# A change to a kernel

A Trainium2 kernel in Tile. Each change is traced through the code before it is run; then its result is given, and at the end why.

## The inputs

From the reference program:

~~~python
D_MODEL = 1024
BATCH = 1
SEQ = 2048
DEPTH = 1
MIX_WIDTH = D_MODEL
GLA_HEADS = 4
GLA_DK = 64
GLA_DV = 128
GLA_QK = GLA_HEADS * GLA_DK
GLA_V = GLA_HEADS * GLA_DV
GLA_GATE_RANK = 16
GLA_GATE_NORM = 16.0
HGRN_HEADS = 4
HGRN_DF = 128
HGRN_DV = 128
HGRN_F = HGRN_HEADS * HGRN_DF
HGRN_V = HGRN_HEADS * HGRN_DV
D_FF = 4 * D_MODEL
CHUNK = 64
EPS = 1e-6
IN_SPLITS = (GLA_QK, GLA_QK, GLA_V, GLA_V, GLA_GATE_RANK, HGRN_F, HGRN_F, HGRN_V, HGRN_V)
IN_COLS = sum(IN_SPLITS)
kernel_name = "hybrid_gla_hgrn2_sandwich_block"
_drawn_inputs = setup_inputs
def setup_inputs(seed: int = 0) -> dict:
    key = jax.random.key(seed)
    ks = jax.random.split(key, 16)
    f32 = jnp.float32
    def nrm(k, shape, fan_in):
        return jax.random.normal(k, shape, f32) * (fan_in ** -0.5)
    def gain(k, shape):
        return 1.0 + 0.02 * jax.random.normal(k, shape, f32)
    return {
        "x": jax.random.normal(ks[0], (BATCH, SEQ, D_MODEL), f32),
        "w_in": nrm(ks[1], (DEPTH, D_MODEL, IN_COLS), D_MODEL),
        "w_gk_up": nrm(ks[2], (DEPTH, GLA_GATE_RANK, GLA_QK), GLA_GATE_RANK),
        "b_gk": 0.02 * jax.random.normal(ks[3], (DEPTH, GLA_QK), f32),
        "gla_norm_w": gain(ks[4], (DEPTH, GLA_V)),
        "hgrn_norm_w": gain(ks[5], (DEPTH, HGRN_V)),
        "hgrn_lower_bounds": 0.01 * jax.random.normal(ks[6], (DEPTH + 1, HGRN_F), f32),
        "w_out": nrm(ks[7], (DEPTH, MIX_WIDTH, D_MODEL), MIX_WIDTH),
        "pre_mix_norm": gain(ks[8], (DEPTH, D_MODEL)),
        "post_mix_norm": gain(ks[9], (DEPTH, D_MODEL)),
        "pre_mlp_norm": gain(ks[10], (DEPTH, D_MODEL)),
        "post_mlp_norm": gain(ks[11], (DEPTH, D_MODEL)),
        "w_up": nrm(ks[12], (DEPTH, D_MODEL, D_FF), D_MODEL),
        "w_down": nrm(ks[13], (DEPTH, D_FF, D_MODEL), D_FF),
    }
def setup_inputs(seed=0):
    import zlib
    import numpy as np
    out = dict(_drawn_inputs(seed))
    spreads = {}
    factors = {'b_gk': 8.0,
     'gla_norm_w': 74.749,
     'hgrn_norm_w': 70.787,
     'hgrn_lower_bounds': 56.634,
     'post_mix_norm': 10.173,
     'pre_mlp_norm': 41.018,
     'post_mlp_norm': 58.079}
    for name, (base, spread) in spreads.items():
        noise = np.random.default_rng([zlib.crc32(name.encode()), seed]).standard_normal(out[name].shape)
        drawn = base * np.exp(spread * noise) if base else spread * noise
        out[name] = __import__('jax').numpy.asarray(drawn.astype(out[name].dtype))
    for name, factor in factors.items():
        out[name] = (out[name] * factor).astype(out[name].dtype)
    return out
~~~

## The kernel

This version passes the check below. Lines that stand in the diff are not repeated here, as marked.

~~~python
from contextlib import ExitStack
import numpy as np
import concourse.bass as bass
from concourse import mybir
F32 = mybir.dt.float32
F32R = mybir.dt.float32r
I32 = mybir.dt.int32
AF = mybir.ActivationFunctionType
ALU = mybir.AluOpType
AX = mybir.AxisListType
PSUM = bass.MemoryType.PSUM
DRAM = bass.MemoryType.DRAM
P = 128
T = 2048
D = 1024
KT = D // P
FF = 4096
# ... lines 18 to 23 stand in the diff
GLA_SCALE = 1.0 / 16.0
GQ, GK, GV, GG, GLR, HQ, HF, HI, HG = 0, 256, 512, 1024, 1536, 1552, 2064, 2576, 3088
class Layer:
    def __init__(self, tc, io, consts, exact):
# ... lines 28 to 44 stand in the diff
        return hi, lo
    def mm3(self, out, a, b, i, n):
        mm = self.nc.tensor.matmul
# ... lines 48 to 258 stand in the diff
            nc.vector.tensor_max(flag, flag, f)
            nc.vector.tensor_scalar_mul(f, r[:, 0, :], -1.0)
            nc.vector.tensor_max(flag, flag, f)
            nc.vector.tensor_copy(r[:, 1, :], mid)
            nc.scalar.activation(r, r, AF.Exp, scale=scale)
            nc.vector.tensor_scalar(g, g, LIMIT / scale, -LIMIT / scale, ALU.min, ALU.max)
            e = self.ct()
            nc.scalar.activation(e, g, AF.Exp, scale=-scale)
# ... lines 267 to 329 stand in the diff
                for h in range(2):
                    rows = slice(64 * h, 64 * h + 64)
                    nc.tensor.matmul(U[rows, cols], kT[:, j * P + 64 * h:j * P + 64 * h + 64],
                                     v[:, j, h * P:(h + 1) * P], start=True, stop=True)
            else:
                nc.tensor.matmul(U[:, cols], kT[:, cols], v[:, j, i * P:(i + 1) * P], start=True, stop=True)
        S = self.S[si]
        St = self.ct()
        for j in range(NCH):
            cols = slice(j * P, (j + 1) * P)
            dst = St[:, (j + 1) * P:(j + 2) * P] if j < NCH - 1 else S
            if self.exact:
                if j == 0:
                    nc.vector.tensor_copy(St[:, cols], S)
                nc.vector.tensor_scalar_mul(dst, St[:, cols], r[:, 0, j:j + 1])
                nc.vector.tensor_add(dst, dst, U[:, cols])
            else:
                if j == 0:
                    nc.vector.tensor_scalar_mul(St[:, cols], S, r[:, 1, 0:1])
                nc.vector.tensor_add(dst, St[:, cols], U[:, cols])
                if j < NCH - 1:
                    nc.vector.tensor_scalar(dst, dst, r[:, 0, j:j + 1], r[:, 1, j + 1:j + 2], ALU.mult, ALU.mult)
                else:
# ... lines 353 to 417 stand in the diff
                st = self.ct()
                nc.scalar.activation(st, tr, AF.Copy)
                nc.sync.dma_start(
# ... lines 421 to 513 stand in the diff
    with ExitStack() as ctx:
        ent = ctx.enter_context
        cp = ent(tc.tile_pool(name="consts", bufs=1))
        dp = ent(tc.tile_pool(name="scratch", bufs=1, space=DRAM))
        c = {}
        def load(key, shape, dt=F32):
            c[key] = cp.tile(shape, dt, name=f"c_{key}")
            nc.sync.dma_start(c[key], io[key])
        def const(key, shape, val):
# ... lines 523 to 530 stand in the diff
        const("flag_b", [P, NCH], 0.0)
        const("fmin", [P, 1], 1.0)
# ... lines 533 to 540 stand in the diff
            nc.vector.tensor_scalar(w[:, NCH:2 * NCH], c["flag_b"], LIMIT, None, ALU.is_le)
            nc.vector.tensor_scalar(w[:, 2 * NCH:], c["fmin"], 2.0 ** -60, None, ALU.is_ge)
            cnt = cp.tile([P, 1], F32, name="fl_cnt")
            nc.vector.tensor_reduce(cnt, w, AX.X, ALU.add)
            tot = fps.tile([1, 1], F32, name="fl_tot")
            nc.tensor.matmul(tot, c["ones"][:, 0:1], cnt, start=True, stop=True)
            toti = cp.tile([1, 1], I32, name="fl_int")
            nc.vector.tensor_copy(toti, tot)
            good = P * (2 * NCH + 1)
# ... lines 550 to 557 stand in the diff
    out = {}
    x = a["x"].reshape(T, D)
    out["x"] = x
    out["xT"] = np.ascontiguousarray(x.T)
    out["w_in"] = a["w_in"][0]
    out["w_gk_up"] = a["w_gk_up"][0]
    out["b_gk"] = np.ascontiguousarray(a["b_gk"].reshape(2, P).T)
    out["norm_w"] = np.ascontiguousarray(
        np.concatenate([a["gla_norm_w"][0], a["hgrn_norm_w"][0]]).reshape(8, P).T)
    out["hgrn_lower_bounds"] = np.ascontiguousarray(a["hgrn_lower_bounds"].reshape(2, 4, P).transpose(2, 1, 0))
    out["w_out"] = a["w_out"][0]
    for k in ("pre_mix_norm", "pre_mlp_norm"):
        out[k] = np.ascontiguousarray(a[k].reshape(KT, P).T)
    for k in ("post_mix_norm", "post_mlp_norm"):
        out[k] = a[k].reshape(1, D)
# ... lines 573 to 584 stand in the diff
            m = (i // (2 * h) == j // (2 * h)) & (i % (2 * h) >= h) & (j % (2 * h) < h)
        else:
            m = i == j
        lm.append(np.tile(m.astype(np.int32), (1, NCH)))
    out["lmask"] = np.stack(lm)
    return out
def kernel(**inputs):
    import concourse.bacc as _bacc
    import concourse.tile as _tile
    from concourse.bass_utils import run_bass_kernel_spmd as _run
    nc = _bacc.Bacc("TRN2", target_bir_lowering=False, num_devices=1)
    arrays, io = {}, {}
    for name, a in _layout(inputs).items():
        arrays[f"in_{name}"] = a
        io[name] = nc.dram_tensor(f"in_{name}", a.shape, mybir.dt.from_np(a.dtype), kind="ExternalInput").ap()
    io["out"] = nc.dram_tensor("out_0", (T, D), F32, kind="ExternalOutput").ap()
    with _tile.TileContext(nc) as tc:
        build(tc, io)
    r = _run(nc, [arrays], core_ids=[0])
    return r.results[0]["out_0"].reshape(1, T, D)
~~~

## The check

Each version is built for the chip and then run in the instruction-level simulator with its race detector on. The run must end, and the outputs must be finite and agree with the reference within bounds. A version can fail by a data race, a semaphore race, a deadlock, NaN or inf, wrong values, a read of memory that it has not written, or a refusal by the build. The simulator fills memory that was never written with NaN and refuses most reads of bytes that still belong to an earlier tile. Tile gives a tile its slot at its first write; tiles of one tag take their slots in the order in which the code first writes them, while other ready work may be reordered; a deadlock over slots is found when the kernel is built.

## Change 1, to the kernel above

~~~diff
--- before.py
+++ after.py
@@ -18,6 +18,10 @@
 TB = 512
 NBLK = T // TB
 NCH = TB // P
+TM = 1024
+GF = 2
+NG = FF // P // GF
+WM = 528
 EPS = 1e-6
 LIMIT = 64.0
 LEVELS = (64, 32, 16, 8, 4, 2, 1, 0)
@@ -28,17 +32,40 @@
         self.tc, self.nc, self.io, self.c, self.exact = tc, tc.nc, io, consts, exact
         self.tag = "x" if exact else "f"
         self.n = 0
+    def run(self, h1d, h2d):
+        tc = self.tc
+        with ExitStack() as ctx:
+            self.sb = ctx.enter_context(tc.tile_pool(name=f"sb{self.tag}", bufs=1))
+            self.ps = ctx.enter_context(tc.tile_pool(name=f"ps{self.tag}", bufs=1, space=PSUM))
+            self.mixer(h1d, h2d)
+            self.mlp(h1d, h2d)
     def name(self, s):
         self.n += 1
         return f"{s}_{self.tag}{self.n}"
-    def t(self, pool, shape, tag, dt=F32, bufs=None):
-        kw = {} if bufs is None else {"bufs": bufs}
-        return pool.tile(shape, dt, tag=tag, name=self.name(tag), **kw)
-    def split(self, hi, lo, raw, gain=None):
-        nc = self.nc
+    SLOTS = {"act": 32, "ws": 4, "wsr": 2, "wm": 16, "wmr": 2, "wide": 8, "ct": 14}
+    def t(self, shape, tag, dt=F32, bufs=None):
+        n = self.SLOTS[tag] if bufs is None else bufs
+        if self.exact and tag in ("ct", "wmr"):
+            n -= 1
+        return self.sb.tile(shape, dt, tag=tag, name=self.name(tag), bufs=n)
+    def ct(self):
+        return self.t([P, TB], "ct")
+    def aslot(self):
+        return self.t([P, TB], "act", F32R)
+    def zp(self):
+        return self.ps.tile([P, TB], F32, tag="zp", name=self.name("zp"), bufs=4)
+    def at(self):
+        return self.ps.tile([P, TB], F32, tag="at", name=self.name("at"), bufs=4)
+    def static(self, key, shape):
+        tl = self.sb.tile(shape, F32, name=self.name(key), bufs=1)
+        self.nc.sync.dma_start(tl, self.io[key])
+        return tl
+    def split(self, hi, lo, raw, gain=None, eng=None):
+        nc = self.nc
+        eng = nc.vector if eng is None else eng
         if gain is None:
             nc.scalar.activation(hi, raw, AF.Copy)
-            nc.vector.tensor_sub(lo, raw, hi.bitcast(F32))
+            eng.tensor_sub(lo, raw, hi.bitcast(F32))
         else:
             nc.scalar.activation(hi, raw, AF.Copy, scale=gain)
             nc.vector.scalar_tensor_tensor(lo, raw, gain, hi.bitcast(F32), ALU.mult, ALU.subtract)
@@ -48,211 +75,208 @@
         mm(out, a[0], b[0], start=i == 0, stop=False)
         mm(out, a[0], b[1], start=False, stop=False)
         mm(out, a[1], b[0], start=False, stop=i == n - 1)
-    def rstd(self, pool, ss, width, n):
-        nc = self.nc
-        ms = self.t(pool, [P, n], "ms", bufs=4)
+    def rstd(self, ss, width, n):
+        nc = self.nc
+        ms = self.t([P, n], "ms", bufs=4)
         nc.vector.tensor_scalar(ms, ss, 1.0 / width, EPS, ALU.mult, ALU.add)
-        r = self.t(pool, [P, n], "rs", bufs=4)
+        r = self.t([P, n], "rs", bufs=8)
         nc.gpsimd.tensor_tensor(r, ms, self.c["neghalf"][:, :n], ALU.pow)
         return r
-    def sigmoid(self, out, e):
-        nc = self.nc
-        nc.vector.tensor_scalar_add(e, e, 1.0)
-        nc.vector.reciprocal(out, e)
+    def sigmoid(self, out, z):
+        nc = self.nc
+        nc.scalar.activation(out, z, AF.Exp, scale=-1.0)
+        nc.scalar.activation(out, out, AF.Ln, bias=1.0)
+        nc.scalar.activation(out, out, AF.Exp, scale=-1.0)
     def mixer(self, h1d, h2d):
-        tc, nc, io, c = self.tc, self.nc, self.io, self.c
-        with ExitStack() as ctx:
-            ent = ctx.enter_context
-            self.act = ent(tc.tile_pool(name=f"act{self.tag}", bufs=1))
-            self.wp = ent(tc.tile_pool(name=f"wp{self.tag}", bufs=1))
-            self.tp = ent(tc.tile_pool(name=f"tp{self.tag}", bufs=1))
-            self.sp = ent(tc.tile_pool(name=f"sp{self.tag}", bufs=1))
-            self.ps = ent(tc.tile_pool(name=f"ps{self.tag}", bufs=1, space=PSUM))
-            self.setup_mixer()
-            hn = self.prepare(0)
-            for b in range(NBLK):
-                self.hn, self.oT = hn, []
-                for u in range(4):
-                    self.unit(u)
-                if b + 1 < NBLK:
-                    hn = self.prepare(b + 1)
-                self.out_proj(b * TB, h1d, h2d)
+        r = self.stats(0)
+        self.setup_mixer()
+        hn = self.prepare(0, r)
+        for b in range(NBLK):
+            self.hn, self.oT = hn, {}
+            for u in (0, 2, 3, 1):
+                self.unit(u)
+                if u == 3 and b + 1 < NBLK:
+                    r = self.stats(b + 1)
+            if b + 1 < NBLK:
+                hn = self.prepare(b + 1, r)
+            self.out_proj(b * TB, h1d, h2d)
     def setup_mixer(self):
-        nc, sp, io = self.nc, self.sp, self.io
-        def load(key, shape):
-            tl = sp.tile(shape, F32, name=self.name(key))
-            nc.sync.dma_start(tl, io[key])
-            return tl
-        self.pre_mix = load("pre_mix_norm", [P, KT])
-        self.normw = load("norm_w", [P, 8])
-        self.b_gk = load("b_gk", [P, 2])
-        self.wgk = load("w_gk_up", [16, 256])
-        lbr = load("hgrn_lower_bounds", [P, 4, 2])
-        self.post_mix = sp.tile([P, D], F32, name=self.name("post_mix"))
-        nc.sync.dma_start(self.post_mix, io["post_mix_norm"].broadcast_to([P, D]))
-        mx = sp.tile([P, 4], F32, name=self.name("lbm"))
+        nc, sb = self.nc, self.sb
+        self.pre_mix = self.static("pre_mix_norm", [P, KT])
+        self.normw = self.static("norm_w", [P, 8])
+        self.b_gk = self.static("b_gk", [P, 2])
+        wgk = self.t([P, TB], "ct")[:16, :256]
+        nc.sync.dma_start(wgk, self.io["w_gk_up"])
+        hi, lo = (sb.tile([16, 256], F32R, name=self.name("wgk"), bufs=1) for _ in range(2))
+        self.wgk = self.split(hi, lo, wgk)
+        lbr = self.static("hgrn_lower_bounds", [P, 4, 2])
+        self.post = self.t([P, D], "post", bufs=1)
+        nc.sync.dma_start(self.post, self.io["post_mix_norm"].broadcast_to([P, D]))
+        def small(key, shape=(P, 4)):
+            return sb.tile(list(shape), F32, name=self.name(key), bufs=1)
+        mx, e, den, self.lb, self.oml = small("lbm"), small("lbe", (P, 4, 2)), small("lbd"), small("lb"), small("oml")
         nc.vector.tensor_max(mx, lbr[:, :, 0], lbr[:, :, 1])
-        e = sp.tile([P, 4, 2], F32, name=self.name("lbe"))
         for r in range(2):
             nc.vector.tensor_sub(e[:, :, r], lbr[:, :, r], mx)
         nc.scalar.activation(e, e, AF.Exp)
-        den = sp.tile([P, 4], F32, name=self.name("lbd"))
         nc.vector.tensor_add(den, e[:, :, 0], e[:, :, 1])
         nc.vector.reciprocal(den, den)
-        self.lb = sp.tile([P, 4], F32, name=self.name("lb"))
         nc.vector.tensor_mul(self.lb, e[:, :, 0], den)
-        self.oml = sp.tile([P, 4], F32, name=self.name("oml"))
         nc.vector.tensor_scalar(self.oml, self.lb, -1.0, 1.0, ALU.mult, ALU.add)
-        self.S = []
+        self.S, self.PT, self.npt = [], [], 0
         for i in range(6):
-            s = sp.tile([P, P], F32, name=self.name("S"))
-            nc.vector.memset(s, 0.0)
-            self.S.append(s)
-        self.PT = []
+            self.S.append(small("S", (P, P)))
+            nc.vector.memset(self.S[-1], 0.0)
         for i in range(2):
-            s = sp.tile([P, TB], F32, name=self.name("PT"))
-            nc.vector.memset(s, 0.0)
-            self.PT.append(s)
-        self.npt = 0
-    def prepare(self, b):
-        nc, io, c, tp = self.nc, self.io, self.c, self.tp
-        t0 = b * TB
-        rb = self.t(self.ps, [P, TB], "zp", bufs=4)
+            self.PT.append(small("PT", (P, TB)))
+            nc.vector.memset(self.PT[-1], 0.0)
+    def stats(self, b):
+        nc = self.nc
+        out = []
         for t in range(NCH):
-            x = self.t(tp, [P, D], "wide", bufs=5)
-            nc.sync.dma_start(x, io["x"][t0 + t * P:t0 + (t + 1) * P, :])
-            ss = self.t(tp, [P, 1], "ss", bufs=6)
+            x = self.t([P, D], "wide")
+            nc.sync.dma_start(x, self.io["x"][b * TB + t * P:b * TB + (t + 1) * P, :])
+            ss = self.t([P, 1], "ss", bufs=6)
             nc.scalar.activation(x, x, AF.Square, accum_out=ss)
-            r = self.rstd(tp, ss, D, 1)
-            dg = self.t(tp, [P, P], "dg", bufs=2)
-            nc.vector.tensor_scalar_mul(dg, c["ident"], r)
+            out.append(self.rstd(ss, D, 1))
+        return out
+    def prepare(self, b, r):
+        nc, io, c = self.nc, self.io, self.c
+        rb = self.zp()
+        for t in range(NCH):
+            dg = self.t([P, P], "sq", bufs=2)
+            nc.vector.tensor_scalar_mul(dg, c["ident"], r[t])
             nc.tensor.matmul(rb[:, t * P:(t + 1) * P], c["ones"], dg, start=True, stop=True)
         hn = []
         for k in range(KT):
-            xt = self.ct()
-            nc.sync.dma_start(xt, io["xT"][k * P:(k + 1) * P, t0:t0 + TB])
+            xt = self.t([P, TB], "act")
+            nc.sync.dma_start(xt, io["xT"][k * P:(k + 1) * P, b * TB:(b + 1) * TB])
             nc.vector.scalar_tensor_tensor(xt, xt, self.pre_mix[:, k:k + 1], rb, ALU.mult, ALU.mult)
             hn.append(self.split(self.aslot(), self.aslot(), xt))
         return hn
-    def wstat(self, col, width=P):
-        nc = self.nc
-        raw = self.t(self.wp, [P, KT, P], "wsr", bufs=2)[:, :, :width]
-        nc.sync.dma_start(raw, self.io["w_in"][:, col:col + width].rearrange("(k p) n -> p k n", p=P))
-        hi, lo = (self.t(self.wp, [P, KT, P], "ws", F32R, bufs=4)[:, :, :width] for _ in range(2))
+    def wstat(self, src, col):
+        raw = self.t([P, KT, P], "wsr")
+        self.nc.sync.dma_start(raw, src[:, col:col + P].rearrange("(k p) n -> p k n", p=P))
+        hi, lo = (self.t([P, KT, P], "ws", F32R) for _ in range(2))
         return self.split(hi, lo, raw)
-    def zchan(self, col, width=P):
-        hi, lo = self.wstat(col, width)
-        ps = self.t(self.ps, [P, TB], "zp", bufs=4)[:width]
+    def zchan(self, col):
+        hi, lo = self.wstat(self.io["w_in"], col)
+        ps = self.zp()
         for k in range(KT):
             self.mm3(ps, (hi[:, k, :], lo[:, k, :]), self.hn[k], k, KT)
         return ps
-    def wmov(self, src, pieces):
-        nc = self.nc
-        out = []
-        for k in range(KT):
-            raw = self.t(self.wp, [P, 512], "wmr", bufs=1 if self.exact else 2)
-            for dst, col, n in pieces:
-                nc.sync.dma_start(raw[:, dst:dst + n], src[k * P:(k + 1) * P, col:col + n])
-            hi, lo = (self.t(self.wp, [P, 512], "wm", F32R, bufs=16) for _ in range(2))
-            out.append(self.split(hi, lo, raw))
-        return out
-    def ct(self):
-        return self.t(self.tp, [P, TB], "ct", bufs=12)
-    def aslot(self):
-        return self.t(self.act, [P, TB], "act", F32R, bufs=32)
+    def wmov(self, src, k, pieces, eng=None):
+        width = sum(n for _, n in pieces)
+        raw = self.t([P, WM], "wmr")[:, :width]
+        at = 0
+        for col, n in pieces:
+            self.nc.sync.dma_start(raw[:, at:at + n], src[k * P:(k + 1) * P, col:col + n])
+            at += n
+        hi, lo = (self.t([P, WM], "wm", F32R)[:, :width] for _ in range(2))
+        return self.split(hi, lo, raw, eng=eng)
     def unit(self, u):
-        nc, io, c, tp, exact = self.nc, self.io, self.c, self.tp, self.exact
-        gla = u < 2
-        p = u % 2
+        gla, p = u < 2, u % 2
         if u == 0:
-            gl = self.zchan(GLR, 16)
-            self.glr = self.t(tp, [16, TB], "glr", bufs=2)
-            nc.scalar.activation(self.glr, gl, AF.Copy)
-        tiles = []
-        if gla:
-            y = self.t(self.ps, [P, TB], "zp", bufs=4)
-            nc.tensor.matmul(y, self.wgk[:, p * P:(p + 1) * P], self.glr, start=True, stop=True)
-            bias = self.b_gk[:, p:p + 1]
-            e = self.ct()
-            g = self.ct()
-            nc.scalar.activation(e, y, AF.Abs, bias=bias)
-            nc.vector.tensor_scalar(g, y, bias, 0.0, ALU.add, ALU.min)
-            nc.scalar.activation(e, e, AF.Exp, scale=-1.0)
-            nc.scalar.activation(e, e, AF.Ln, bias=1.0)
-            nc.vector.tensor_sub(g, g, e)
-            qz = self.zchan(GQ + p * P)
-            q = self.ct()
-            nc.scalar.activation(q, qz, AF.Copy, scale=0.125)
-            kz = self.zchan(GK + p * P)
-            k = self.ct()
-            nc.scalar.activation(k, kz, AF.Copy)
-            tiles.append(self.decays(q, k, g, GLA_SCALE, p))
+            v, sg = self.values(u)
+            tiles = [self.gla_tile(p)]
         else:
-            for i in range(2):
-                h = 2 * p + i
-                fz = self.zchan(HF + h * P)
-                e = self.ct()
-                g = self.ct()
-                k = self.ct()
-                nc.scalar.activation(e, fz, AF.Exp, scale=-1.0)
-                self.sigmoid(e, e)
-                nc.vector.tensor_scalar(k, e, self.oml[:, h:h + 1], self.lb[:, h:h + 1], ALU.mult, ALU.add)
-                self.log_decay(g, k)
-                nc.vector.tensor_scalar(k, k, -1.0, 1.0, ALU.mult, ALU.add)
-                qz = self.zchan(HQ + h * P)
-                e = self.ct()
-                nc.scalar.activation(e, qz, AF.Exp, scale=-1.0)
-                self.sigmoid(e, e)
-                q = self.ct()
-                nc.vector.tensor_mul(q, qz, e)
-                tiles.append(self.decays(q, k, g, 1.0, 2 + h))
-        vc, gc = (GV, GG) if gla else (HI, HG)
-        w = self.wmov(io["w_in"], ((0, vc + p * 256, 256), (256, gc + p * 256, 256)))
-        v = self.t(tp, [P, NCH, 256], "vg", bufs=3)
-        sg = self.t(tp, [P, NCH, 256], "vg", bufs=3)
-        for t in range(NCH):
-            z = self.t(self.ps, [P, TB], "zp", bufs=4)
-            for kk in range(KT):
-                a = tuple(s[:, t * P:(t + 1) * P] for s in self.hn[kk])
-                self.mm3(z, a, w[kk], kk, KT)
-            nc.scalar.activation(v[:, t, :], z[:, :256], AF.Copy)
-            e = self.t(tp, [P, 256], "ge", bufs=2)
-            nc.scalar.activation(e, z[:, 256:], AF.Exp, scale=-1.0)
-            self.sigmoid(e, e)
-            nc.vector.tensor_mul(sg[:, t, :], z[:, 256:], e)
+            tiles = [self.gla_tile(p)] if gla else [self.hgrn_tile(2 * p + i) for i in range(2)]
+            v, sg = self.values(u)
         for i, tl in enumerate(tiles):
-            si = p if gla else 2 + 2 * p + i
-            St = self.states(tl, v, gla, i, si)
+            St = self.states(tl, v, gla, i, p if gla else 2 + 2 * p + i)
             for h in range(2) if gla else (i,):
                 rows = slice(64 * h, 64 * h + 64) if gla else slice(0, P)
                 self.head(u, h, rows, tl, St, v, sg)
+    def gla_tile(self, p):
+        nc, c = self.nc, self.c
+        y = self.zp()
+        self.mm3(y, tuple(w[:, p * P:(p + 1) * P] for w in self.wgk), self.glr, 0, 1)
+        bias = self.b_gk[:, p:p + 1]
+        e, g = self.ct(), self.ct()
+        nc.scalar.activation(e, y, AF.Abs, bias=bias)
+        nc.vector.tensor_scalar(g, y, bias, 0.0, ALU.add, ALU.min)
+        nc.scalar.activation(e, e, AF.Exp, scale=-1.0)
+        nc.scalar.activation(e, e, AF.Ln, bias=1.0)
+        nc.vector.tensor_sub(g, g, e)
+        q, k = self.ct(), self.ct()
+        nc.scalar.activation(q, self.zchan(GQ + p * P), AF.Copy, scale=0.125)
+        nc.scalar.activation(k, self.zchan(GK + p * P), AF.Copy)
+        return self.decays(q, k, g, GLA_SCALE)
+    def hgrn_tile(self, h):
+        nc = self.nc
+        fz = self.zchan(HF + h * P)
+        g, k = self.ct(), self.ct()
+        self.sigmoid(k, fz)
+        nc.vector.tensor_scalar(k, k, self.oml[:, h:h + 1], self.lb[:, h:h + 1], ALU.mult, ALU.add)
+        self.log_decay(g, k)
+        nc.vector.tensor_scalar(k, k, -1.0, 1.0, ALU.mult, ALU.add)
+        qz = self.zchan(HQ + h * P)
+        q = self.ct()
+        self.sigmoid(q, qz)
+        nc.vector.tensor_mul(q, qz, q)
+        return self.decays(q, k, g, 1.0)
+    def values(self, u):
+        nc, io, c = self.nc, self.io, self.c
+        gla, p = u < 2, u % 2
+        vc, gc = (GV, GG) if gla else (HI, HG)
+        pieces = [(vc + p * 256, 256), (gc + p * 256, 256)]
+        if u == 0:
+            pieces.insert(1, (GLR, 16))
+        w = [self.wmov(io["w_in"], k, pieces, nc.gpsimd) for k in range(KT)]
+        v = self.t([P, NCH, 256], "wide")
+        sg = self.t([P, NCH, 256], "wide")
+        if u == 0:
+            gt = self.at()
+        for t in range(NCH):
+            tok = slice(t * P, (t + 1) * P)
+            parts = ((0, 512),) if u else ((0, 272), (272, 528))
+            zs = []
+            for lo, hi in parts:
+                z = self.zp()[:, :hi - lo]
+                for k in range(KT):
+                    self.mm3(z, tuple(s[:, tok] for s in self.hn[k]), tuple(s[:, lo:hi] for s in w[k]), k, KT)
+                zs.append(z)
+            zv, zg = (zs[0][:, :256], zs[-1][:, -256:])
+            nc.scalar.activation(v[:, t, :], zv, AF.Copy)
+            if u == 0:
+                gl = self.t([P, 16], "gl", bufs=2)
+                nc.vector.tensor_copy(gl, zs[0][:, 256:272])
+                nc.tensor.transpose(gt[:16, tok], gl, c["ident"])
+            e = self.t([P, 256], "ge", bufs=1)
+            self.sigmoid(e, zg)
+            nc.vector.tensor_mul(sg[:, t, :], zg, e)
+        if u == 0:
+            hi, lo = (self.t([P, TB], "glr", F32R, bufs=2)[:16] for _ in range(2))
+            self.glr = self.split(hi, lo, gt[:16])
+        return v, sg
     def log_decay(self, g, f):
         nc = self.nc
         nc.scalar.activation(g, f, AF.Ln)
         if self.exact:
-            small = self.t(self.tp, [P, TB], "cti", I32, bufs=1)
+            small = self.t([P, TB], "cti", I32, bufs=1)
             nc.vector.tensor_scalar(small, f, 2.0 ** -40, None, ALU.is_lt)
             gs = self.ct()
             nc.scalar.activation(gs, f, AF.Ln, scale=2.0 ** 64)
             nc.vector.tensor_scalar_add(gs, gs, -64.0 * float(np.log(2.0)))
             nc.vector.copy_predicated(g, small, gs)
         else:
-            m = self.t(self.tp, [P, 1], "fm", bufs=4)
+            m = self.t([P, 1], "fm", bufs=4)
             nc.vector.tensor_reduce(m, f, AX.X, ALU.min)
             nc.vector.tensor_tensor(self.c["fmin"], self.c["fmin"], m, ALU.min)
-    def decays(self, q, k, g, scale, idx):
-        nc, c, tp = self.nc, self.c, self.tp
+    def decays(self, q, k, g, scale):
+        nc, c = self.nc, self.c
         b = self.ct()
-        nc.vector.tensor_tensor_scan(b, c["reset"], g, 0.0, ALU.mult, ALU.add)
+        for j in range(NCH):
+            cols = slice(j * P, (j + 1) * P)
+            nc.vector.tensor_tensor_scan(b[:, cols], c["ones"], g[:, cols], 0.0, ALU.mult, ALU.add)
         b3 = b.rearrange("p (c t) -> p c t", t=P)
-        d = g.rearrange("p (c t) -> p c t", t=P)
         last = b3[:, :, P - 1]
-        tl = {}
+        r = self.t([P, 2, NCH], "r", bufs=6)
         if not self.exact:
             mid = b3[:, :, 63]
+            d = g.rearrange("p (c t) -> p c t", t=P)
             nc.vector.tensor_sub(d, b3, b3[:, :, 63:64].broadcast_to([P, NCH, P]))
-            r = self.t(tp, [P, 2, NCH], "r", bufs=6)
-            f = self.t(tp, [P, NCH], "fl", bufs=4)
+            f = self.t([P, NCH], "fl", bufs=4)
             nc.vector.tensor_sub(r[:, 0, :], last, mid)
             flag = c["flag_a"] if scale != 1.0 else c["flag_b"]
             nc.vector.tensor_sub(f, b3[:, :, 0], mid)
@@ -267,63 +291,58 @@
             nc.vector.tensor_mul(k, k, e)
             nc.scalar.activation(g, g, AF.Exp, scale=scale)
             nc.vector.tensor_mul(q, q, g)
-            tl.update(q=q, k=k, r=r)
-        else:
-            heads = (slice(0, 64), slice(64, P)) if scale != 1.0 else (slice(0, P),)
-            pts = [self.next_pt() for _ in heads]
-            for l, h in enumerate(LEVELS):
-                mask = self.t(tp, [P, TB], "cti", I32, bufs=1)
-                nc.sync.dma_start(mask, self.io["lmask"][l])
-                if h:
-                    ql, kl = self.ct(), self.ct()
-                    bl = b.rearrange("p (n w) -> p n w", w=2 * h)
-                    nb = TB // (2 * h)
-                    q3 = ql.rearrange("p (n w) -> p n w", w=2 * h)
-                    nc.vector.tensor_sub(q3, bl, bl[:, :, h - 1:h].broadcast_to([P, nb, 2 * h]))
-                    nc.vector.tensor_scalar_max(kl, ql, 0.0)
-                    nc.vector.tensor_scalar_min(ql, ql, 0.0)
-                    nc.scalar.activation(ql, ql, AF.Exp, scale=scale)
-                    nc.scalar.activation(kl, kl, AF.Exp, scale=-scale)
-                    nc.vector.tensor_mul(ql, ql, q)
-                    nc.vector.tensor_mul(kl, kl, k)
-                else:
-                    ql, kl = q, k
-                for rows, pt in zip(heads, pts):
-                    self.scores(pt, ql, kl, rows, mask)
-            r = self.t(tp, [P, 2, NCH], "r", bufs=6)
-            nc.scalar.activation(r[:, 0, :], last, AF.Exp, scale=scale)
-            e = self.ct()
-            e3 = e.rearrange("p (c t) -> p c t", t=P)
-            nc.vector.tensor_sub(e3, b3[:, :, P - 1:P].broadcast_to([P, NCH, P]), b3)
-            nc.scalar.activation(e, e, AF.Exp, scale=scale)
-            nc.vector.tensor_mul(k, k, e)
-            nc.scalar.activation(b, b, AF.Exp, scale=scale)
-            nc.vector.tensor_mul(q, q, b)
-            tl.update(q=q, k=k, r=r, pts=pts)
-        return tl
+            return dict(q=q, k=k, r=r)
+        heads = (slice(0, 64), slice(64, P)) if scale != 1.0 else (slice(0, P),)
+        pts = [self.next_pt() for _ in heads]
+        for l, h in enumerate(LEVELS):
+            mask = self.t([P, TB], "cti", I32, bufs=1)
+            nc.sync.dma_start(mask, self.io["lmask"][l])
+            if h:
+                ql, kl = self.ct(), self.ct()
+                nb = TB // (2 * h)
+                bl, q3 = (z.rearrange("p (n w) -> p n w", w=2 * h) for z in (b, ql))
+                nc.vector.tensor_sub(q3, bl, bl[:, :, h - 1:h].broadcast_to([P, nb, 2 * h]))
+                nc.vector.tensor_scalar_max(kl, ql, 0.0)
+                nc.vector.tensor_scalar_min(ql, ql, 0.0)
+                nc.scalar.activation(ql, ql, AF.Exp, scale=scale)
+                nc.scalar.activation(kl, kl, AF.Exp, scale=-scale)
+                nc.vector.tensor_mul(ql, ql, q)
+                nc.vector.tensor_mul(kl, kl, k)
+            else:
+                ql, kl = q, k
+            for rows, pt in zip(heads, pts):
+                self.scores(pt, ql, kl, rows, mask.rearrange("p (c t) -> p c t", t=P))
+        nc.scalar.activation(r[:, 0, :], last, AF.Exp, scale=scale)
+        e = self.ct()
+        e3 = e.rearrange("p (c t) -> p c t", t=P)
+        nc.vector.tensor_sub(e3, b3[:, :, P - 1:P].broadcast_to([P, NCH, P]), b3)
+        nc.scalar.activation(e, e, AF.Exp, scale=scale)
+        nc.vector.tensor_mul(k, k, e)
+        nc.scalar.activation(b, b, AF.Exp, scale=scale)
+        nc.vector.tensor_mul(q, q, b)
+        return dict(q=q, k=k, r=r, pts=pts)
     def next_pt(self):
-        pt = self.PT[self.npt % len(self.PT)]
         self.npt += 1
-        return pt
+        return self.PT[self.npt % len(self.PT)]
     def scores(self, pt, q, k, rows, mask):
         nc = self.nc
-        sc = self.t(self.ps, [P, TB], "sc", bufs=1)
+        sc = self.at()
         for j in range(NCH):
             a, m, e = j * P, j * P + 64, (j + 1) * P
             nc.tensor.matmul(sc[0:64, a:e], k[rows, a:m], q[rows, a:e], start=True, stop=True)
             nc.tensor.matmul(sc[64:P, m:e], k[rows, m:e], q[rows, m:e], start=True, stop=True)
-        nc.vector.copy_predicated(pt[0:64], mask[0:64], sc[0:64])
-        half = [z[64:P].rearrange("p (c t) -> p c t", t=P)[:, :, 64:] for z in (pt, mask, sc)]
-        nc.vector.copy_predicated(*half)
+        pt3, sc3 = (z.rearrange("p (c t) -> p c t", t=P) for z in (pt, sc))
+        nc.vector.copy_predicated(pt3[0:64], mask[0:64], sc3[0:64])
+        nc.vector.copy_predicated(pt3[64:P, :, 64:], mask[64:P, :, 64:], sc3[64:P, :, 64:])
     def states(self, tl, v, gla, i, si):
-        nc, c, tp = self.nc, self.c, self.tp
+        nc, c = self.nc, self.c
         k, r = tl["k"], tl["r"]
-        tr = self.t(self.ps, [P, TB], "tr", bufs=1)
+        tr = self.at()
         for j in range(NCH):
             nc.tensor.transpose(tr[:, j * P:(j + 1) * P], k[:, j * P:(j + 1) * P], c["ident"])
         kT = self.ct()
         nc.scalar.activation(kT, tr, AF.Copy)
-        U = self.t(self.ps, [P, TB], "u", bufs=1)
+        U = self.at()
         for j in range(NCH):
             cols = slice(j * P, (j + 1) * P)
             if gla:
@@ -353,65 +372,66 @@
                     nc.vector.tensor_scalar_mul(dst, dst, r[:, 0, j:j + 1])
         return St
     def head(self, u, h, rows, tl, St, v, sg):
-        nc, c, tp = self.nc, self.c, self.tp
+        nc, c = self.nc, self.c
         q, k = tl["q"], tl["k"]
         if self.exact:
             pt = tl["pts"][h if len(tl["pts"]) > 1 else 0]
         else:
             pt = self.next_pt()
-            self.scores(pt, q, k, rows, c["cmask"])
-        o = self.t(self.ps, [P, TB], "o", bufs=1)
+            self.scores(pt, q, k, rows, c["cmask"].unsqueeze(1).broadcast_to([P, NCH, P]))
+        o = self.at()
         hc = slice(h * P, (h + 1) * P)
-        ss = self.t(tp, [P, NCH], "ss4", bufs=4)
+        ss = self.t([P, NCH], "ss4", bufs=4)
         for j in range(NCH):
             cols = slice(j * P, (j + 1) * P)
             nc.tensor.matmul(o[:, cols], pt[:, cols], v[:, j, hc], start=True, stop=False)
             nc.tensor.matmul(o[:, cols], q[rows, cols], St[rows, cols], start=False, stop=True)
-        sq = self.t(tp, [P, P], "sq", bufs=2)
+        sq = self.t([P, P], "sq", bufs=2)
         for j in range(NCH):
             nc.scalar.activation(sq, o[:, j * P:(j + 1) * P], AF.Square, accum_out=ss[:, j:j + 1])
-        rs = self.rstd(tp, ss, P, NCH)
+        rs = self.rstd(ss, P, NCH)
         og = self.ct()
         for j in range(NCH):
             cols = slice(j * P, (j + 1) * P)
             nc.vector.scalar_tensor_tensor(og[:, cols], o[:, cols], rs[:, j:j + 1], sg[:, j, hc],
                                            ALU.mult, ALU.mult)
-        tr = self.t(self.ps, [P, TB], "tr", bufs=1)
+        tr = self.at()
         for j in range(NCH):
             nc.tensor.transpose(tr[:, j * P:(j + 1) * P], og[:, j * P:(j + 1) * P], c["ident"])
-        self.oT.append(self.split(self.aslot(), self.aslot(), tr, self.normw[:, 2 * u + h:2 * u + h + 1]))
+        n = 2 * u + h
+        self.oT[n] = self.split(self.aslot(), self.aslot(), tr, self.normw[:, n:n + 1])
     def out_proj(self, t0, h1d, h2d):
-        nc, io, c, tp = self.nc, self.io, self.c, self.tp
-        mix = [self.t(tp, [P, D], "wide", bufs=5) for _ in range(NCH)]
-        ss = [self.t(tp, [P, 2], "ssm", bufs=8) for _ in range(NCH)]
+        nc, io, c = self.nc, self.io, self.c
+        mix = [self.t([P, D], "wide") for _ in range(NCH)]
+        ss = [self.t([P, 2], "ssm", bufs=8) for _ in range(NCH)]
         for half in range(2):
             hc = slice(half * 512, half * 512 + 512)
-            w = self.wmov(io["w_out"], ((0, half * 512, 512),))
+            order = list(self.oT)
+            w = [self.wmov(io["w_out"], k, ((half * 512, 512),), nc.gpsimd) for k in order]
             for t in range(NCH):
-                z = self.t(self.ps, [P, TB], "zp", bufs=4)
-                for k in range(KT):
-                    a = tuple(s[:, t * P:(t + 1) * P] for s in self.oT[k])
-                    self.mm3(z, a, w[k], k, KT)
+                z = self.zp()
+                for i, k in enumerate(order):
+                    self.mm3(z, tuple(s[:, t * P:(t + 1) * P] for s in self.oT[k]), w[i], i, KT)
                 nc.scalar.activation(mix[t][:, hc], z, AF.Copy)
                 junk = self.ct()
                 nc.scalar.activation(junk, z, AF.Square, accum_out=ss[t][:, half:half + 1])
         for t in range(NCH):
             tok = slice(t0 + t * P, t0 + (t + 1) * P)
-            tot = self.t(tp, [P, 1], "ss", bufs=6)
+            tot = self.t([P, 1], "ss", bufs=6)
             nc.vector.tensor_add(tot, ss[t][:, 0:1], ss[t][:, 1:2])
-            r = self.rstd(tp, tot, D, 1)
+            r = self.rstd(tot, D, 1)
             h1 = mix[t]
-            x = self.t(tp, [P, D], "wide", bufs=5)
+            x = self.t([P, D], "wide")
             nc.sync.dma_start(x, io["x"][tok, :])
-            nc.vector.scalar_tensor_tensor(h1, h1, r, self.post_mix, ALU.mult, ALU.mult)
+            nc.vector.scalar_tensor_tensor(h1, h1, r, self.post, ALU.mult, ALU.mult)
             nc.vector.tensor_add(h1, h1, x)
             nc.sync.dma_start(h1d[tok, :], h1)
-            tot = self.t(tp, [P, 1], "ss", bufs=6)
+            tot = self.t([P, 1], "ss", bufs=6)
             nc.scalar.activation(x, h1, AF.Square, accum_out=tot)
-            r = self.rstd(tp, tot, D, 1)
+            r = self.rstd(tot, D, 1)
             nc.vector.tensor_scalar_mul(x, h1, r)
             for hh in range(2):
-                tr = self.t(self.ps, [P, TB], "tr", bufs=1)
+                tr = self.at()
                 for j in range(4):
                     kk = hh * 4 + j
                     nc.tensor.transpose(tr[:, j * P:(j + 1) * P], x[:, kk * P:(kk + 1) * P], c["ident"])
@@ -421,93 +441,78 @@
                     h2d[hh * 512:hh * 512 + 512, tok].rearrange("(k p) t -> p k t", p=P),
                     st.rearrange("p (k t) -> p k t", t=P))
     def mlp(self, h1d, h2d):
-        tc, nc, io, c = self.tc, self.nc, self.io, self.c
-        TM = 1024
-        NS = TM // 512
-        NT = TM // P
-        GF = 2
-        NG = FF // P // GF
-        with ExitStack() as ctx:
-            ent = ctx.enter_context
-            mp = ent(tc.tile_pool(name=f"mp{self.tag}", bufs=1))
-            ps = ent(tc.tile_pool(name=f"mps{self.tag}", bufs=1, space=PSUM))
-            gain = mp.tile([P, KT], F32, name=self.name("pre_mlp"))
-            nc.sync.dma_start(gain, io["pre_mlp_norm"])
-            post = mp.tile([P, D], F32, name=self.name("post_mlp"))
-            nc.sync.dma_start(post, io["post_mlp_norm"].broadcast_to([P, D]))
-            def load_h2(s):
-                t0 = s * TM
-                out = []
-                for k in range(KT):
-                    row = []
-                    for m in range(NS):
-                        raw = self.t(mp, [P, 512], "tmp", bufs=6)
-                        nc.sync.dma_start(raw, h2d[k * P:(k + 1) * P, t0 + m * 512:t0 + (m + 1) * 512])
-                        hi = self.t(mp, [P, 512], "h2", F32R, bufs=2 * KT * NS)
-                        lo = self.t(mp, [P, 512], "h2", F32R, bufs=2 * KT * NS)
-                        row.append(self.split(hi, lo, raw, gain[:, k:k + 1]))
-                    out.append(row)
-                return out
-            def up(h2, g):
-                out = []
-                for f in range(g * GF, g * GF + GF):
-                    raw = self.t(mp, [P, KT, P], "wur", bufs=2)
-                    nc.sync.dma_start(raw, io["w_up"][:, f * P:(f + 1) * P].rearrange("(k p) n -> p k n", p=P))
-                    whi, wlo = (self.t(mp, [P, KT, P], "wu", F32R, bufs=4) for _ in range(2))
-                    self.split(whi, wlo, raw)
-                    row = []
-                    for m in range(NS):
-                        z = self.t(ps, [P, 512], "up", bufs=3)
-                        for k in range(KT):
-                            self.mm3(z, (whi[:, k, :], wlo[:, k, :]), h2[k][m], k, KT)
-                        r = self.t(mp, [P, 512], "tmp", bufs=6)
-                        nc.scalar.activation(r, z, AF.Relu)
-                        hi, lo = (self.t(mp, [P, 512], "u2", F32R, bufs=4 * GF * NS) for _ in range(2))
-                        nc.vector.tensor_mul(r, r, r)
-                        row.append(self.split(hi, lo, r))
-                    out.append(row)
-                return out
-            def down(acc, u2, g):
-                w = []
-                for f in range(g * GF, g * GF + GF):
-                    raw = self.t(mp, [P, D], "wdr", bufs=2)
-                    nc.sync.dma_start(raw, io["w_down"][f * P:(f + 1) * P, :])
-                    hi, lo = (self.t(mp, [P, D], "wd", F32R, bufs=6) for _ in range(2))
-                    w.append(self.split(hi, lo, raw))
-                for t in range(NT):
-                    for half in range(2):
-                        hc = slice(half * 512, half * 512 + 512)
-                        z = self.t(ps, [P, 512], "dn", bufs=5)
-                        for i in range(GF):
-                            m, tt = divmod(t, 4)
-                            a = tuple(s[:, tt * P:(tt + 1) * P] for s in u2[i][m])
-                            self.mm3(z, a, tuple(s[:, hc] for s in w[i]), i, GF)
-                        if g == 0:
-                            nc.scalar.activation(acc[t][:, hc], z, AF.Copy)
-                        else:
-                            nc.vector.tensor_add(acc[t][:, hc], acc[t][:, hc], z)
-            for s in range(T // TM):
-                h2 = load_h2(s)
-                acc = [self.t(mp, [P, D], "acc", bufs=NT) for _ in range(NT)]
-                prev = None
-                for g in range(NG):
-                    u2 = up(h2, g)
-                    if prev is not None:
-                        down(acc, prev, g - 1)
-                    prev = u2
-                down(acc, prev, NG - 1)
-                for t in range(NT):
-                    tok = slice(s * TM + t * P, s * TM + (t + 1) * P)
-                    a = acc[t]
-                    h1 = self.t(mp, [P, D], "wdr", bufs=2)
-                    nc.sync.dma_start(h1, h1d[tok, :])
-                    junk = self.t(mp, [P, D], "wdr", bufs=2)
-                    tot = self.t(mp, [P, 1], "ss", bufs=4)
-                    nc.scalar.activation(junk, a, AF.Square, accum_out=tot)
-                    r = self.rstd(mp, tot, D, 1)
-                    nc.vector.scalar_tensor_tensor(a, a, r, post, ALU.mult, ALU.mult)
-                    nc.vector.tensor_add(h1, h1, a)
-                    nc.sync.dma_start(io["out"][tok, :], h1)
+        nc, io = self.nc, self.io
+        self.pre_mlp = self.static("pre_mlp_norm", [P, KT])
+        self.post = self.t([P, D], "post", bufs=1)
+        nc.sync.dma_start(self.post, io["post_mlp_norm"].broadcast_to([P, D]))
+        for s in range(T // TM):
+            h2 = self.load_h2(s, h2d)
+            acc = [self.t([P, D], "wide") for _ in range(TM // P)]
+            u2 = [self.up(h2, f) for f in range(GF)]
+            for g in range(NG):
+                nxt = []
+                w = [self.wdown(f) for f in range(g * GF, (g + 1) * GF)]
+                for m in range(TM // 512):
+                    if g + 1 < NG:
+                        nxt.append(self.up(h2, (g + 1) * GF + m))
+                    self.down(acc, u2, w, g, m)
+                u2 = nxt
+            for t in range(TM // P):
+                self.finish(s * TM + t * P, acc[t], h1d)
+    def load_h2(self, s, h2d):
+        out = [[None] * (TM // 512) for _ in range(KT)]
+        for m in range(TM // 512):
+            for k in range(KT):
+                t0 = s * TM + m * 512
+                raw = self.t([P, 512], "act")
+                self.nc.sync.dma_start(raw, h2d[k * P:(k + 1) * P, t0:t0 + 512])
+                out[k][m] = self.split(self.aslot(), self.aslot(), raw, self.pre_mlp[:, k:k + 1])
+        return out
+    def up(self, h2, f):
+        nc = self.nc
+        hi, lo = self.wstat(self.io["w_up"], f * P)
+        row = []
+        for m in range(TM // 512):
+            z = self.zp()
+            for k in range(KT):
+                self.mm3(z, (hi[:, k, :], lo[:, k, :]), h2[k][m], k, KT)
+            r = self.ct()
+            nc.scalar.activation(r, z, AF.Relu)
+            uh, ul = (self.t([P, TB], "ct", F32R) for _ in range(2))
+            nc.vector.tensor_mul(r, r, r)
+            row.append(self.split(uh, ul, r))
+        return row
+    def wdown(self, f):
+        return [self.wmov(self.io["w_down"], f, ((half * 512, 512),)) for half in range(2)]
+    def down(self, acc, u2, w, g, m):
+        nc = self.nc
+        for tt in range(4):
+            t = 4 * m + tt
+            for half in range(2):
+                hc = slice(half * 512, half * 512 + 512)
+                z = self.at()
+                for i in range(GF):
+                    self.mm3(z, tuple(s[:, tt * P:(tt + 1) * P] for s in u2[i][m]), w[i][half], i, GF)
+                if g == 0:
+                    nc.scalar.activation(acc[t][:, hc], z, AF.Copy)
+                else:
+                    nc.vector.tensor_add(acc[t][:, hc], acc[t][:, hc], z)
+    def finish(self, t0, a, h1d):
+        nc = self.nc
+        ss = self.t([P, 2], "ssm", bufs=8)
+        for half in range(2):
+            junk = self.t([P, 512], "glr", bufs=2)
+            nc.scalar.activation(junk, a[:, half * 512:half * 512 + 512], AF.Square, accum_out=ss[:, half:half + 1])
+        tot = self.t([P, 1], "ss", bufs=6)
+        nc.vector.tensor_add(tot, ss[:, 0:1], ss[:, 1:2])
+        r = self.rstd(tot, D, 1)
+        for half in range(2):
+            hc = slice(half * 512, half * 512 + 512)
+            h1 = self.t([P, 512], "glr", bufs=2)
+            nc.sync.dma_start(h1, h1d[t0:t0 + P, hc])
+            nc.vector.scalar_tensor_tensor(a[:, hc], a[:, hc], r, self.post[:, hc], ALU.mult, ALU.mult)
+            nc.vector.tensor_add(a[:, hc], a[:, hc], h1)
+        nc.sync.dma_start(self.io["out"][t0:t0 + P, :], a)
 def build(tc, io, force=False):
     nc = tc.nc
     nc.scalar.preload_act_table_set("natural_log_exp_and_others")
@@ -523,8 +528,7 @@
             c[key] = cp.tile(shape, F32, name=f"c_{key}")
             nc.vector.memset(c[key], val)
         load("ident", [P, P])
-        load("reset", [P, TB])
-        load("cmask", [P, TB], I32)
+        load("cmask", [P, P], I32)
         const("ones", [P, P], 1.0)
         const("neghalf", [P, NCH], -0.5)
         const("flag_a", [P, NCH], 0.0)
@@ -533,8 +537,7 @@
         h1d = dp.tile([T, D], F32, name="h1_scratch")
         h2d = dp.tile([D, T], F32, name="h2_scratch")
         fast = Layer(tc, io, c, False)
-        fast.mixer(h1d, h2d)
-        fast.mlp(h1d, h2d)
+        fast.run(h1d, h2d)
         with tc.tile_pool(name="flagps", bufs=1, space=PSUM) as fps:
             w = cp.tile([P, 2 * NCH + 1], F32, name="fl_ok")
             nc.vector.tensor_scalar(w[:, :NCH], c["flag_a"], LIMIT / GLA_SCALE, None, ALU.is_le)
@@ -550,8 +553,7 @@
             ok = nc.values_load(toti[0:1, 0:1], min_val=0, max_val=good)
         with tc.If(ok < (good + 1 if force else good)):
             slow = Layer(tc, io, c, True)
-            slow.mixer(h1d, h2d)
-            slow.mlp(h1d, h2d)
+            slow.run(h1d, h2d)
 _OUT = "out"
 def _layout(inp):
     a = {k: np.ascontiguousarray(v) for k, v in inp.items()}
@@ -573,12 +575,9 @@
     out["w_up"] = a["w_up"][0]
     out["w_down"] = a["w_down"][0]
     out["ident"] = np.eye(P, dtype=np.float32)
-    reset = np.ones((P, TB), np.float32)
-    reset[:, ::P] = 0.0
-    out["reset"] = reset
     j = np.arange(P)[:, None]
     i = np.arange(P)[None, :]
-    out["cmask"] = np.tile((j <= i).astype(np.int32), (1, NCH))
+    out["cmask"] = (j <= i).astype(np.int32)
     lm = []
     for h in LEVELS:
         if h:
~~~

### Trace

**Step 1. The hunks in order.**
- Constants: `TM`, `GF`, `NG`, `WM` become module level.
- `Layer`: new `run` opens one SBUF pool and one PSUM pool for the mixer and MLP. `SLOTS` fixes the counts: act 32, ws 4, wsr 2, wm 16, wmr 2, wide 8, ct 14, with ct and wmr one lower when exact. PSUM has `zp` 4 and `at` 4. `split` takes an engine.
- `rstd`: `rs` goes to 8 slots. `sigmoid` becomes Exp, Ln, Exp.
- `mixer`: `stats` is separate from `prepare`, unit order is 0, 2, 3, 1, and `oT` is a dict.
- `setup_mixer`: `wgk` is split to F32R; `post` is one tag shared with the MLP.
- `prepare`: `dg` moves to tag `sq`, `xt` to tag `act`.
- `wstat`, `zchan`, `wmov`: widths and tags; `wmov` handles one k-tile.
- `unit`, `gla_tile`, `hgrn_tile`, `values`: the low-rank gate columns join the unit 0 moving weights.
- `decays`, `scores`, `states`, `head`: per-chunk scan, [P, P] `cmask`, all attention banks on `at`.
- `out_proj`: weights in the order of `oT`.
- `mlp`: rewritten as `load_h2`, `up`, `wdown`, `down`, `finish`, with `h2` and `raw` on `act`, `u2` on `ct`, `acc` on `wide`.
- `build`, `_layout`: `run` is called, `reset` goes, `cmask` shrinks.

**Step 2. Is there space?** The large tags: act 65536, ws 16384, wsr 8192, wm 16 x 2112 = 33792, wmr 4224, wide 32768, ct 28672. They sum to 189568 bytes. Then post 4096, sq 1024, ge 1024, glr 4096, PT 4096, S 3072, wgk 2048: 19456, giving 209024. Small tiles at 32 bytes each: ms 4, rs 8, ss 6, ssm 8, fm 4, fl 4, r 6, ss4 4 are 44 slots, 1408 bytes; gl takes 128, ten statics 320. That is 210880. Constants are ident, cmask and ones at 1536, plus about 256: near 212672. The Trainium skill's SBUF page gives about 208 KiB usable. It fits by only about 160 bytes on 32-byte padding. The exact layer drops 2048 + 2112 and adds 2048 for `cti`. PSUM is 4 + 4 banks, exactly 8, and `fl_tot` comes after `run` has closed its pool.

**Step 3. Unit 0 values.** Pieces become (GV,256), (GLR,16), (GG,256), width 528 = `WM`. Parts (0,272) and (272,528) cover 272 and 256 columns, each within one bank. `zs[0][:, :256]` is v, `zs[0][:, 256:272]` is the gate input, `zs[-1][:, -256:]` is g. The transpose of [128,16] fills `gt[:16, tok]` for four t before `split` reads `gt[:16]`. `self.glr` is set before `gla_tile(0)`, and unit 1 reads it later. The `glr` tag has two slots, replaced per block only after unit 1. GpSimd in `wmov` subtracts SBUF operands only, so the PSUM ban is not met.

**Step 4. Does the state arithmetic still match?** The old scan multiplied by `reset`, zero at each chunk start. The new one starts each 128-column scan at 0.0 with ones as multiplier: the same sums. `cmask` was tiled four times and is now broadcast over NCH. `out_proj` pairs `self.oT[k]` with the rows of `w_out` for that k through `order`, here 0, 1, 4, 5, 6, 7, 2, 3. Only the summation order changes.

**Step 5. `rs` and `wide` in the mixer.** `stats(b + 1)` after unit 3 leaves four `rs` live; unit 1 adds two, at most 6 of 8. `wide`: v and sg of unit 3, four x that die at once, v and sg of unit 1: 8. `out_proj` holds four mix tiles and one x. No cycle shows.

**Step 6. `act` in `prepare`.** For b = 0 all 32 are free. For b = 1, `oT` holds 16, and the old `hn` has freed 16 after unit 1. At k = 7 there are 14 new tiles, then `xt` 15, hi 16, and lo asks for a 17th. `xt` cannot go, since `tensor_sub(lo, raw, ...)` reads it. Does something else release a slot? `out_proj` follows in the code, reads only `oT` in this tag and writes no `act` tile. It can be scheduled while lo waits: it needs zp, wm, wmr, ct, wide and at, none held by the stalled lo. Its last matmuls release `oT`, and lo proceeds. Tight, though not a cycle.

**Step 7. `act` in `load_h2`.** The lines are `raw = self.t([P, 512], "act")` and `out[k][m] = self.split(self.aslot(), self.aslot(), raw, ...)`. The loop makes 2 x 8 = 16 pairs, 32 kept tiles, from 32 slots.
- First trip (m = 0, k = 0): raw 1, hi 2, lo 3, then raw is freed: 2 held.
- Middle trip (m = 1, k = 0): 16 held, peak 19, then 18.
- Last trip (m = 1, k = 7): 30 held, raw 31, hi 32, lo needs a 33rd.

Is raw free before lo's first write? No: `scalar_tensor_tensor(lo, raw, gain, hi.bitcast(F32), ...)` is that first write and reads both raw and hi.

**Step 8. Can later work free an `act` slot, as in step 6?** Every h2 tile is read by `up(h2, f)` for all f from 0 to 31, so a release needs the last f. `up(h2, 0)` with m = 1 needs the missing lo at k = 7, so its z never completes. Its `r`, tag `ct`, is never first written, and all later `ct` tiles, including the r of `up(h2, 1)`, stand behind it in code order. The zp banks then fill: f=0 m=1, f=1 m=0, f=1 m=1, f=2 m=0. The matmuls of f = 31 are never reached. lo waits for an h2 release, which waits for `up`, which waits for lo. The loops are Python loops, so the cycle is in the build. No schedule avoids it; the tiles of the mixer are already counted as free.

**Step 9. Remaining places.** In `mlp`, `ct` holds 8 u2 tiles, plus 4 and an r during the first `up`: 13, which the exact layer's 13 just holds. `down` with m = 0 frees four before the next `up`. `wide` has 8 slots for 8 acc tiles, and `finish` uses `glr` for its transients. `wm` needs 8 of 16 per group. `post` has one slot: the MLP load waits for the last `out_proj` read. The sigmoid forms exp(-ln(1+exp(-z))), the same function; extreme z could overflow exp(-z), as it could in the old form.

**Step 10. Weighing.** The space margin in step 2 is thin and could end in a refusal if the padding differs. The slot cycle of steps 7 and 8 is certain: 33 tiles of tag `act` must be live at once over 32 slots, and no independent work releases one. The forecast is a deadlock over slots found at build, in the fast layer's first `load_h2`.

Verdict before the run: it deadlocks (chance of passing: 4 in 100).

### Result

The version deadlocked.

~~~text
DeadlockException: Deadlock detected!
Tile ws_f2155_10410 (needed by I-10412, InstActivation from kernel.py::67) is waiting for a slot of tag 'ws' of pool 'sbf' (bufs=4); all of that tag's slots are held by ws_f2121_10246, ws_f2122_10247, ws_f2132_10316, ws_f2133_10317.
Tile wsr_f2204_10700 (needed by I-10701, InstDMACopy from kernel.py::159) is waiting for a slot of tag 'wsr' of pool 'sbf' (bufs=2); all of that tag's slots are held by wsr_f2154_10408, wsr_f2173_10542.
Tile wmr_f2248_10980 (needed by I-10981, InstDMACopy from kernel.py::173) is waiting for a slot of tag 'wmr' of pool 'sbf' (bufs=2); all of that tag's slots are held by wmr_f2242_10968, wmr_f2245_10974.
Tile wm_f2243_10970 (needed by I-10972, InstActivation from kernel.py::67) is waiting for a slot of tag 'wm' of pool 'sbf' (bufs=16); all of that tag's slots are held by wm_f2143_10386, wm_f2144_10387, wm_f2146_10392, wm_f2147_10393, wm_f2149_10398, wm_f2150_10399, wm_f2152_10404, wm_f2153_10405, wm_f2193_10678, wm_f2194_10679, wm_f2196_10684, wm_f2197_10685, wm_f2199_10690, wm_f2200_10691, wm_f2202_10696, wm_f2203_10697.
Tile at_f2169_10510 (needed by I-10511, InstMatmult from kernel.py::75) is waiting for a slot of tag 'at' of pool 'psf' (bufs=4); all of that tag's slots are held by at_f2165_10478, at_f2166_10486, at_f2167_10494, at_f2168_10502.
Tile act_f2111_10233 (needed by I-10235, InstTensorScalarPtr from kernel.py::71) is waiting for a slot of tag 'act' of pool 'sbf' (bufs=32); all of that tag's slots are held by act_f2065_10142, act_f2066_10143, act_f2068_10148, act_f2069_10149, act_f2071_10154, act_f2072_10155, act_f2074_10160, act_f2075_10161, act_f2077_10166, act_f2078_10167, act_f2080_10172, act_f2081_10173, act_f2083_10178, act_f2084_10179, act_f2086_10184, act_f2087_10185, act_f2089_10190, act_f2090_10191, act_f2092_10196, act_f2093_10197, act_f2095_10202, act_f2096_10203, act_f2098_10208, act_f2099_10209, act_f2101_10214 [cut]
[cut]
~~~

## Trying a fix

Steps 7 and 8 found this fault. `act_f2111_10233` is the `lo` of the sixteenth pair in `load_h2`: 15 pairs, the raw tile and `hi` fill `bufs=32`. The list is cut after `act_f2101_10214`. A repair must give `raw` a slot outside `act`.

~~~diff
--- before.py
+++ after.py
@@ -465,5 +465,5 @@
             for k in range(KT):
                 t0 = s * TM + m * 512
-                raw = self.t([P, 512], "act")
+                raw = self.ct()
                 self.nc.sync.dma_start(raw, h2d[k * P:(k + 1) * P, t0:t0 + 512])
                 out[k][m] = self.split(self.aslot(), self.aslot(), raw, self.pre_mlp[:, k:k + 1])
~~~

With `raw` on `ct`, `act` holds exactly the 32 kept tiles. For `s = 1` at most 8 `u2` tiles still hold `ct`, leaving 6 slots, or 5 when exact, and `up` peaks at 13 as before. No bytes are added. The remaining risks are the thin SBUF total, the exact layer with its 13 `ct` slots, and a fault in later stages that the deadlock hid. A pass is likely. Chance of passing: 82 in 100.

The patched version passed the check.

The run confirms that the staging tile's place on `act` was the fault. The patched version was not run on a chip. The patch cures the fault for the check. It gives up slack on `ct`, now shared with `u2`. The forecast's "at most 8 `u2` tiles" is false: until `down` with `g = NG - 2` and m = 1 frees four, 12 can be held. That leaves 2 slots, or 1 when exact, without a cycle. "A repair must give `raw` a slot outside `act`" is too strict: writing `lo` over `raw` would also avoid the 33rd tile. Another place to mend is `raw` on tag `glr`. Writing `lo` over `raw` was not run.

## Why change 1 failed

The rule is that a new tile of a full tag waits until an earlier tile of that tag has had its last use, and that wait must not depend on the new tile. Tile's slot allocation sets it, and the build finds the cycle. Before the change `raw` had tag `tmp` with 6 slots, and the 32 kept tiles had tag `h2` with `bufs=2 * KT * NS`, which is 32.

On a chip. The build stops while the instructions are being ordered, so no program exists and nothing reaches a chip.

The trace in hindsight. Steps 7 and 8 decided it. Step 8 is false in one detail, that the fourth `zp` bank goes to f=2 m=0: the message shows the weights of f = 2 waiting for a `ws` slot while f = 0 and f = 1 hold all four, so the matmuls of f = 2 cannot start. The cycle does not depend on this. Step 9 on `ct` agrees with the code: the m = 0 `up` runs with 8 u2 tiles held, and `down` m = 0 frees four before the m = 1 `up`. The tight `prepare` of step 6 closed no cycle, as that step said; the patched version leaves it as it was and passes. The space sum of step 2 is borne out as far as fitting goes: the patched version adds no bytes and was built.

To carry over. When a staging tile is moved onto the tag of the tiles split from it, count the live tiles of that tag at the last trip, with the staging tile included, and look for a release that does not depend on the tile that waits.
